# A change to a kernel

A Trainium2 kernel in raw Bass. Each change is traced through the code before it is run; then its result is given, and at the end why.

## The inputs

From the reference program:

~~~python
D_MODEL = 1024
BATCH = 1
SEQ = 256
DEPTH = 1
CHUNK = 64
MEM_LEN = 256
CONV_DIM = D_MODEL
CONV_WIDTH = 3
SB_HEADS = 16
SB_HEAD_DIM = 64
SB_DIM = SB_HEADS * SB_HEAD_DIM
SB_BLOCK = 128
X_HEADS = 4
X_HEAD_DIM = 256
X_DIM = X_HEADS * X_HEAD_DIM
N_BRANCH = 3
D_FF = 4 * D_MODEL
EPS = 1e-6
IN_SPLITS = [CONV_DIM, CONV_DIM, CONV_DIM, SB_DIM, SB_DIM, SB_DIM, X_DIM, N_BRANCH * D_MODEL]
IN_COLS = int(sum(IN_SPLITS))
DEPTH_2 = 2
FOX_HEADS = 8
FOX_HEAD_DIM = 64
FOX_WIDTH = FOX_HEADS * FOX_HEAD_DIM
RET_HEADS = 4
RET_HEAD_DIM = 128
RET_WIDTH = RET_HEADS * RET_HEAD_DIM
MIX_WIDTH = FOX_WIDTH + RET_WIDTH
IN_COLS_2 = 3 * FOX_WIDTH + FOX_HEADS + 4 * RET_WIDTH
D_FF_2 = 4 * D_MODEL
Q_BLOCK = 128
RET_CHUNK = 128
ROPE_BASE = 10000.0
LN_EPS = 1e-5
GN_EPS = 1e-5
DEEPNORM_ALPHA = (2 * DEPTH_2) ** 0.25
DEEPNORM_BETA = (8 * DEPTH_2) ** -0.25
_drawn_inputs = setup_inputs
def setup_inputs(seed=0):
    out = dict(first_inputs(seed))
    for name, value in second_inputs(seed + 1).items():
        if name != "x":
            out[name + "_2"] = value
    return out
def setup_inputs(seed=0):
    import zlib
    import numpy as np
    out = dict(_drawn_inputs(seed))
    spreads = {}
    factors = {'g_mix': 2.689,
     'g_mem': 8.0,
     'q_norm_g': 8.0,
     'k_norm_g': 8.0,
     'g_mlp': 3.034,
     'ret_gn_g_2': 8.0}
    for name, (base, spread) in spreads.items():
        noise = np.random.default_rng([zlib.crc32(name.encode()), seed]).standard_normal(out[name].shape)
        drawn = base * np.exp(spread * noise) if base else spread * noise
        out[name] = __import__('jax').numpy.asarray(drawn.astype(out[name].dtype))
    for name, factor in factors.items():
        out[name] = (out[name] * factor).astype(out[name].dtype)
    return out
~~~

## The kernel

This version passes the check below. Parts that the changes do not touch are left out, as marked.

~~~python
import numpy as np
import concourse.bass as bass
from concourse import mybir
from contextlib import ExitStack
F32 = mybir.dt.float32
F32R = mybir.dt.float32r
ALU = mybir.AluOpType
ACT = mybir.ActivationFunctionType
AX = mybir.AxisListType
P = 128
D = 1024
T = 256
KT = D // P
# ... lines 14 to 19 left out
GATED = {"sb": 36, "x": 44, "conv": 52}
WO1 = 60
# ... lines 22 to 37 left out
class Steps:
    def __init__(self, eng, sem, base=0):
        self.eng, self.sem, self.base, self.n = eng, sem, base, 0
    def mark(self, ins):
        ins.then_inc(self.sem, 1)
        self.n += 1
    def settle(self):
        self.eng.wait_ge(self.sem, self.base + self.n)
def build(nc, mem_t, x_t, x, w1, w2, wf, rows1, rows2, par1, par2, con1, con2, out):
    with ExitStack() as ctx:
        def sb(name, shape, dt=F32):
# ... lines 49 to 51 left out
        raw = sb("raw", [P, 2, HALF])
        w_hi = sb("w_hi", [P, 4, HALF], F32R)
        w_lo = sb("w_lo", [P, 4, HALF], F32R)
        H_hi, H_lo = sb("H_hi", [P, KT, T], F32R), sb("H_lo", [P, KT, T], F32R)
        R_hi, R_lo = sb("R_hi", [P, KT, T], F32R), sb("R_lo", [P, KT, T], F32R)
        Q_hi, Q_lo = sb("Q_hi", [P, KT, T], F32R), sb("Q_lo", [P, KT, T], F32R)
        B1, B2, B3 = (sb(f"B{i}", [P, KT, T]) for i in (1, 2, 3))
        B4 = sb("B4", [P, KT, T + 2])
        B5, B6, B7 = (sb(f"B{i}", [P, KT, T]) for i in (5, 6, 7))
        spb = sb("spb", [P, 2, 2, 384])
        soft = sb("soft", [P, 2, 384])
        staged = sb("staged", [P, 2, 512])
        sqh = sb("sqh", [P, 2, 512])
        rs = sb("rs", [P, 3, T])
        cst = sb("cst", [P, CONSTS1])
        par = sb("par", [P, PARAMS1])
        lpar = sb("lpar", [P, PARAMS2])
        small = sb("small", [P, 4, 16])
        fgate = sb("fgate", [P, 2, 16])
        ident, gt = cst[:, C_ID:C_ID + P], cst[:, C_GT:C_GT + P]
        le_one = cst[:, C_LE:C_LE + 2 * P]
        le, ones = cst[:, C_LE:C_LE + P], cst[:, C_ONE:C_ONE + P]
        past = cst[:, C_PAST:C_PAST + P]
        one_col = cst[:, C_ONE:C_ONE + 1]
        qs, ks = B1, B2
        vs = B3[:, :, :].rearrange("p a t -> p (a t)").rearrange("p (m n) -> p m n", m=2)
# ... lines 78 to 90 stand in the diff
        stats = rs[:, 0, 0:64].rearrange("p (m n) -> p m n", m=2)
        hid_s = spb[:, :, :, :].rearrange("p a b t -> p (a b t)")[:, 0:1024].rearrange(
            "p (a n) -> p a n", a=2)
        fq, fk = B1[:, 0:4, :], B1[:, 4:8, :]
        b3 = B3[:, :, :].rearrange("p a t -> p (a t)")
        fv = b3[:, 0:1024].rearrange("p (m n) -> p m n", m=2)
        rv = b3[:, 1024:2048].rearrange("p (m n) -> p m n", m=2)
        b4 = B4[:, :, :].rearrange("p a t -> p (a t)")
        inner = b4[:, 0:1536].rearrange("p (h n) -> p h n", h=4)
        rott = b4[:, 1536:2048].rearrange("p (h n) -> p h n", h=2)
        rq, rk = B5[:, 0:4, :], B5[:, 4:8, :]
        rg, ro = B6[:, 0:4, :], B6[:, 4:8, :]
        gsq, gr0 = B1[:, 0:4, :], B1[:, 4:8, :]
# ... lines 104 to 114 left out
        fpt = spb[:, 1, :, :]
        gps = ctx.enter_context(nc.psum_tensor("gps", [P, 4, 512], F32))
        aps = ctx.enter_context(nc.psum_tensor("aps", [P, 4, 512], F32))
        raw_loaded = [sem("raw_loaded0"), sem("raw_loaded1")]
        names = """in_loaded0 in_loaded1 mem_loaded x_loaded par_loaded con_loaded lpar_loaded out_stored
            hi_ready lo_ready gemm_done evac act_step dve_step pads
            nsq nsum nvar nlog nrow nt nhi nlo resid acc_ready sqsum rows_loaded
            t_sq t_var t_log t_z t_tr
            up_tr
            staged_free conv_y cv_hi cv_lo
# ... lines 125 to 131 stand in the diff
        block = ctx.enter_context(nc.Block())
        def acc(m, cp):
            return aps[:, 2 * m + cp, :]
        def wo_acc(m, cp):
            return gps[:, ((1, 2), (3, 0))[m][cp], :]
        def chunk(buf, m, j):
            return buf[:, m, 512 * j:512 * (j + 1)]
        def turned(m, j):
            return aps[:, 2 * m + j, :]
        def operand(buf, m, j):
            return buf[:, 4 * j:4 * j + 4, m * P:(m + 1) * P]
        def four(ap):
            return ap.rearrange("p (a t) -> p a t", a=4)
# ... lines 145 to 157 left out
        def _(sp):
            def load(h0, l, src, first=False, n=HALF):
                if not first:
                    sp.wait_ge(s["lo_ready"], h0 + (l - 1))
                sp.dma_start(raw[:, raw_slot(l), 0:n], src).then_inc(raw_loaded[raw_slot(l)], 16)
            for a in range(2):
                sp.dma_start(B6[:, 4 * a:4 * a + 4, :],
                             x_t[a * D // 2:(a + 1) * D // 2].rearrange("(k p) t -> p k t", p=P))\
# ... lines 166 to 168 left out
            load(0, 0, w1[0], first=True)
            load(0, 1, w1[1], first=True)
# ... lines 171 to 173 left out
            with sp.Fori(0, 17) as i:
                for a in range(2):
                    sp.wait_ge(s["lo_ready"], i * 2 + a + 3)
# ... lines 177 to 179 left out
            def load_main(first, last):
                with sp.Fori(first, last) as i:
                    for a in range(2):
                        sp.wait_ge(s["lo_ready"], i * 2 + a + 37)
# ... lines 184 to 186 left out
            sp.dma_start(g_mlp, rows1[0:1, :].to_broadcast([P, D])).then_inc(s["rows_loaded"], 16)
# ... lines 188 to 191 left out
            for ly in range(LAYERS):
                h0 = ly * HALVES2 + HALVES1
                def load_pair(i):
                    for a in range(2):
                        if i == 1:
                            load(h0, LF + a, wf[ly, a], n=32)
                        else:
                            sp.wait_ge(s["lo_ready"], h0 + 2 * i + a - 1)
# ... lines 200 to 218 left out
                with sp.Fori(13, HALVES2 // 2) as i:
                    for a in range(2):
                        sp.wait_ge(s["lo_ready"], i * 2 + (h0 + a - 1))
# ... lines 222 to 233 left out
        def _(act):
            st = Steps(act, s["act_step"])
            def split(h0, l, n=HALF, start=False):
                act.wait_ge(raw_loaded[raw_slot(l)], raw_count(h0, l))
                if not start:
                    act.wait_ge(s["gemm_done"], h0 + (l - 3))
                act.activation(w_hi[:, ring(l), 0:n], raw[:, raw_slot(l), 0:n], ACT.Copy)\
                   .then_inc(s["hi_ready"], 1)
# ... lines 242 to 244 left out
            def bank(l, ringsize=3):
                return gps[:, l % ringsize, :]
            def two(ap):
                return ap.rearrange("p (a t) -> p a t", a=2)
            def evac(dst, src, done, scale=1.0):
                act.wait_ge(s["gemm_done"], done)
                act.activation(dst, src, ACT.Copy, scale=scale).then_inc(s["evac"], 1)
# ... lines 252 to 289 left out
            def up(h, l, uu, par_, a, fresh=False):
                act.wait_ge(s["gemm_done"], h + (l + 1))
                if not fresh:
                    act.wait_ge(s["ffn_sq"], uu - 1)
                act.activation(staged[:, a, :], up_bank(par_, a), ACT.Relu)\
                   .then_inc(s["ffn_relu"], 1)
                act.wait_ge(s["ffn_relu"], uu + 1)
                t0 = 4 * par_ + 2 * a
                act.activation(Q_hi[:, t0:t0 + 2, :], two(staged[:, a, :]), ACT.Square)\
                   .then_inc(s["ffn_hi"], 1)
            def up_relu(h0, l0, ub, m):
                act.wait_ge(s["gemm_done"], h0 + (l0 + m + 1))
                if ub:
                    act.wait_ge(s["ffn_sq"], ub + m - 1)
                act.activation(staged[:, m, :], up_bank(0, m), ACT.Relu).then_inc(s["ffn_relu"], 1)
            def up_hi(n, ub, m):
                act.wait_ge(s["up_tr"], 2 * n + m + 1)
                act.activation(Q_hi[:, 0:4, m * P:(m + 1) * P], four(up_bank(0, m)), ACT.Copy)\
                   .then_inc(s["ffn_hi"], 1)
# ... lines 309 to 336 left out
            def sb_out(i):
                act.wait_ge(s["sb_o"], i + 1)
                act.activation(Q_hi[:, i, :], gps[:, 3, 0:T], ACT.Copy).then_inc(s["sb_ohi"], 1)
# ... lines 340 to 353 left out
            def head_squares(n):
                i = n % 4
                act.wait_ge(s["evac"], (MK + n if n < 4 else XQ + n - 4) + 1)
# ... lines 357 to 363 left out
            def cx_out(h):
                act.wait_ge(s["cx_o"], h + 1)
                act.activation(ox[:, 2 * h:2 * h + 2, :], two(aps[:, 2, :]), ACT.Copy)\
                   .then_inc(s["cx_oe"], 1)
            def cx_copy(h):
# ... lines 369 to 371 left out
                act.activation(xpt, aps[:, 3, :], ACT.Copy).then_inc(s["cx_pt"], 1)
# ... lines 373 to 385 left out
            rms_norm(0, B1, H_hi)
            for l in range(1, 4):
                split(0, l, start=True)
            staged_n = 0
            for h in range(FFN1):
                ps = bank(h)
                if h < SK:
                    i = h - SQ
                    evac(qs[:, 2 * i:2 * i + 2, :], two(ps), h + 1, scale=0.125)
                elif h < SV:
                    i = h - SK
                    evac(ks[:, 2 * i:2 * i + 2, :], two(ps), h + 1)
                elif h < CC:
                    if (h - SV) % 2:
                        for m in range(2):
                            evac(chunk(vs, m, (h - SV) // 2), bank(h - 1 + m), h + 1)
                elif h < CH:
                    i = h - CC
                    evac(u[:, 2 * i:2 * i + 2, 2:T + 2], two(ps), h + 1)
                elif h < MK:
                    if staged_n >= 2:
                        act.wait_ge(s["staged_free"], staged_n - 1)
                    evac(staged[:, staged_n % 2, :], ps, h + 1)
                    staged_n += 1
                elif h < MV or XQ <= h < XQ + 4:
                    i = h - (MK if h < MV else XQ)
                    evac((kx if h < MV else qx)[:, 2 * i:2 * i + 2, :], two(ps), h + 1)
                elif h < XQ:
                    if (h - MV) % 2:
# ... lines 415 to 435 stand in the diff
                        squares(B7, B5, 2 * a, 2 * a + 2, s["nsq"])
                if h == MEM0 + 2:
                    rms_norm(1, B4, R_hi)
                if SB0 <= h <= SB0 + 18 and h % 2 == 0:
                    t = (h - SB0) // 2
                    if t >= 2:
                        sb_out(t - 2)
                    if t < SB_PAIRS:
                        sb_softplus(t)
                    if 1 <= t <= SB_PAIRS:
# ... lines 446 to 452 left out
                if XQ <= h < XQ + 4:
                    i = h - XQ
                    act.wait_ge(s["gemm_done"], XQ)
                    act.wait_ge(s["conv_y"], i + 1)
                    act.activation(R_hi[:, 2 * i:2 * i + 2, :], y[:, 2 * i:2 * i + 2, :], ACT.Copy)\
# ... lines 458 to 467 left out
                if h == GATED["x"] - 1:
                    act.wait_ge(s["gemm_done"], h + 1)
                    for i in range(4):
                        act.activation(Q_hi[:, 2 * i:2 * i + 2, :], ox[:, 2 * i:2 * i + 2, :], ACT.Copy)\
                           .then_inc(s["ox_hi"], 1)
            mlp_norm()
            act.wait_ge(s["staged_free"], staged_n)
            ffn(0, FFN1, 0)
            for m in range(2):
                turn_hi(N_END, m, H_hi)
            split_gates(HALVES1, 0)
            for ly in range(LAYERS):
                h0 = ly * HALVES2 + HALVES1
                e0 = ly * EVACS2 + EVACS1
                def fox_softplus():
                    act.wait_ge(s["f_logit"], ly + 1)
                    fa = small[:, 0, :]
                    st.mark(act.activation(fa, fgate[:, 0, :], ACT.Abs))
                    st.settle()
                    st.mark(act.activation(fa, fa, ACT.Exp, scale=-1.0))
                    st.settle()
                    act.activation(fa, fa, ACT.Ln, bias=one_col).then_inc(s["f_sp"], 1)
                def fox_out(c):
                    act.wait_ge(s["fx_o"], ly * 8 + (2 * c + 2))
                    act.activation(Q_hi[:, c, :], aps[:, 3, 0:T], ACT.Copy).then_inc(s["fx_ohi"], 1)
                def fox_copy(h):
                    act.wait_ge(s["fx_t"], ly * 8 + (h + 1))
                    act.activation(fpt[:, h % 2, :], aps[:, 2, 0:384], ACT.Copy).then_inc(s["fx_pt"], 1)
# ... lines 496 to 503 left out
                for l in range(LWO):
                    ps = bank(l)
# ... lines 506 to 509 left out
                    elif l == LF + 1:
                        act.wait_ge(s["gemm_done"], done)
                        act.activation(gate_rows, gps[0:FOX_HEADS, LF % 3, 0:T], ACT.Copy)\
                           .then_inc(s["evac"], 1)
# ... lines 514 to 530 left out
                    if l == LFQ:
                        act.wait_ge(s["f_cols"], ly + 1)
                        act.activation(fgate[:, 0, :], gps[:, 3, 0:16], ACT.Copy).then_inc(s["f_gate"], 1)
# ... lines 534 to 542 left out
                    if l == LRG + 1:
# ... lines 544 to 548 left out
                        act.wait_ge(s["evac"], e0 + evac_count(l))
                        act.activation(rsig, rg, ACT.Sigmoid).then_inc(s["rg_sig"], 1)
# ... lines 551 to 559 left out
                        for b in range(2):
                            act.wait_ge(s["gn_y"], ly * 2 + (b + 1))
                            act.activation(Q_hi[:, 4 + 2 * b:6 + 2 * b, :], ro[:, 2 * b:2 * b + 2, :],
                                           ACT.Copy).then_inc(s["gn_hi"], 1)
# ... lines 564 to 571 left out
        def _(dve):
            st = Steps(dve, s["dve_step"])
            def split(h0, l, n=HALF):
                dve.wait_ge(s["hi_ready"], h0 + (l + 1))
                dve.tensor_tensor(w_lo[:, ring(l), 0:n], raw[:, raw_slot(l), 0:n],
                                  w_hi[:, ring(l), 0:n].bitcast(F32), ALU.subtract)\
                   .then_inc(s["lo_ready"], 1)
            def two(ap):
                return ap.rearrange("p (a t) -> p a t", a=2)
            def rsqrt(ps, scale, eps, v, r0, a, r, ready, log, count, done, between=None):
                dve.tensor_scalar(v, ps, scale, eps, ALU.mult, ALU.add).then_inc(ready, 1)
# ... lines 583 to 648 left out
            def sum_done(n, m, j, last):
                if m == 0:
                    dve.wait_ge(s["acc_ready"], 2 * n + j + 1)
                else:
                    dve.wait_ge(s["gemm_done"], last - 1 + j)
            def mlp_norm(last):
# ... lines 655 to 657 left out
                def rooted(m):
                    dve.wait_ge(s["t_sq"], 2 * m + 2)
                    st.settle()
                    dve.tensor_scalar(stats[:, m, 14:15], stats[:, m, 20:21], stats[:, m, 21:22],
                                      EPS_RMS, ALU.add, ALU.add).then_inc(s["t_var"], 1)
# ... lines 663 to 677 left out
            def layer_norm(n, out, hi, lo, last):
# ... lines 679 to 690 left out
                def finished(m, j):
                    t = chunk(X, m, j)
                    dve.scalar_tensor_tensor(t, t, stats[:, m, 17:18], b_row[:, 512 * j:512 * (j + 1)],
                                             ALU.mult, ALU.add).then_inc(s["t_z"], 1)
# ... lines 695 to 718 left out
            def up(uu, par_, a):
                t0 = 4 * par_ + 2 * a
                dve.wait_ge(s["ffn_relu"], uu + 1)
                dve.tensor_tensor(hid_s[:, a, :], staged[:, a, :], staged[:, a, :], ALU.mult)\
                   .then_inc(s["ffn_sq"], 1)
                dve.wait_ge(s["ffn_sq"], uu + 1)
                dve.wait_ge(s["ffn_hi"], uu + 1)
                dve.tensor_tensor(Q_lo[:, t0:t0 + 2, :], two(hid_s[:, a, :]),
                                  Q_hi[:, t0:t0 + 2, :].bitcast(F32), ALU.subtract)\
                   .then_inc(s["hidden"], 1)
            def up_square(ub, m):
                dve.wait_ge(s["ffn_relu"], ub + m + 1)
                dve.tensor_tensor(hid_s[:, m, :], staged[:, m, :], staged[:, m, :], ALU.mult)\
                   .then_inc(s["ffn_sq"], 1)
            def up_lo(ub, m):
                dve.wait_ge(s["ffn_hi"], ub + m + 1)
                t = Q_lo[:, 0:4, m * P:(m + 1) * P]
                dve.tensor_tensor(t, four(up_bank(0, m)),
                                  Q_hi[:, 0:4, m * P:(m + 1) * P].bitcast(F32), ALU.subtract)\
                   .then_inc(s["hidden"], 1)
# ... lines 739 to 772 left out
            def sb_out(i):
                dve.wait_ge(s["sb_ohi"], i + 1)
                dve.tensor_tensor(Q_lo[:, i, :], gps[:, 3, 0:T], Q_hi[:, i, :].bitcast(F32),
                                  ALU.subtract).then_inc(s["sb_olo"], 1)
            def sb_parts(i):
# ... lines 778 to 784 left out
                dve.scalar_tensor_tensor(b, z, 0.0, b, ALU.min, ALU.subtract).then_inc(s["sb_lb"], 1)
            def sb_arg(i):
# ... lines 787 to 789 left out
                dve.tensor_tensor(b, b, aps[:, 2:4, 0:384], ALU.subtract).then_inc(s["sb_arg"], 1)
# ... lines 791 to 793 left out
            def head_norm(n):
# ... lines 795 to 803 left out
                for j in range(2):
                    t = dst[:, 2 * i + j, :]
                    ins = dve.scalar_tensor_tensor(t, t, par[:, g + j:g + j + 1], rs[:, 2, :],
                                                   ALU.mult, ALU.mult)
                ins.then_inc(s["hn_norm"], 1)
            def cx_max(h):
                dve.wait_ge(s["cx_s"], h + 1)
                st.mark(dve.tensor_reduce(small[:, 0, 2 * h:2 * h + 2], two(aps[:, h % 2, :]),
                                          AX.X, ALU.max))
                st.settle()
                dve.tensor_scalar(small[:, 1, 2 * h:2 * h + 2], small[:, 0, 2 * h:2 * h + 2],
                                  -1.0 / 16, None, ALU.mult).then_inc(s["cx_max"], 1)
            def cx_scale(h):
                dve.wait_ge(s["cx_exp"], 2 * h + 2)
                st.mark(dve.reciprocal(small[:, 3, 2 * h:2 * h + 2], small[:, 2, 2 * h:2 * h + 2]))
                st.settle()
                for t in range(2):
                    ins = dve.tensor_scalar(xp[:, t, :], xp[:, t, :],
                                            small[:, 3, 2 * h + t:2 * h + t + 1], None, ALU.mult)
# ... lines 823 to 825 left out
            rms_norm(0, B6, B1, H_hi, H_lo, par[:, G_MIX:G_MIX + KT], between=lambda: split(0, 0))
            for l in range(1, 4):
                split(0, l)
            staged_n = 0
            for h in range(FFN1):
# ... lines 831 to 840 left out
                if CH <= h < MK:
                    dve.wait_ge(s["evac"], h + 1)
                    i = (h - CH) % 4
                    sg = two(staged[:, staged_n % 2, :])
                    staged_n += 1
                    if h < CB:
                        t = u[:, 2 * i:2 * i + 2, 2:T + 2]
                        dve.wait_ge(s["pads"], 1)
                        dve.tensor_tensor(t, t, sg, ALU.mult).then_inc(s["staged_free"], 1)
                        dve.wait_ge(s["staged_free"], staged_n)
                        for tap in (2, 1, 0):
                            for k in (2 * i, 2 * i + 1):
                                wc = par[:, CONVW + 8 * tap + k:CONVW + 8 * tap + k + 1]
                                if tap == 2:
                                    ins = dve.tensor_scalar(y[:, k, :], u[:, k, 2:T + 2], wc, None, ALU.mult)
                                else:
                                    ins = dve.scalar_tensor_tensor(y[:, k, :], u[:, k, tap:T + tap], wc,
                                                                   y[:, k, :], ALU.mult, ALU.add)
                            st.mark(ins)
                            st.settle()
# ... lines 861 to 884 stand in the diff
                if h == MEM0 + 2:
                    rms_norm(1, B7, B4, R_hi, R_lo, par[:, G_MEM:G_MEM + KT])
                    dve.wait_ge(s["nlo"], 8)
                    dve.memset(u[:, :, 0:2], 0.0).then_inc(s["pads"], 1)
                if HN0 <= h < HN0 + 8:
                    head_norm(h - HN0)
                if XQ <= h < XQ + 4:
                    i = h - XQ
                    if i == 0:
                        dve.wait_ge(s["staged_free"], 8)
                        dve.sem_inc(s["conv_y"], 4)
                    dve.wait_ge(s["cv_hi"], i + 1)
                    dve.tensor_tensor(R_lo[:, 2 * i:2 * i + 2, :], y[:, 2 * i:2 * i + 2, :],
                                      R_hi[:, 2 * i:2 * i + 2, :].bitcast(F32), ALU.subtract)\
# ... lines 899 to 903 left out
                if h == GATED["x"] - 1:
                    for i in range(4):
                        dve.wait_ge(s["ox_hi"], i + 1)
                        dve.tensor_tensor(Q_lo[:, 2 * i:2 * i + 2, :], ox[:, 2 * i:2 * i + 2, :],
                                          Q_hi[:, 2 * i:2 * i + 2, :].bitcast(F32), ALU.subtract)\
                           .then_inc(s["ox_lo"], 1)
# ... lines 910 to 914 left out
            for m in range(2):
# ... lines 916 to 918 left out
                turn_lo(N_END, m, H_hi, H_lo)
# ... lines 920 to 922 left out
            for ly in range(LAYERS):
# ... lines 924 to 927 left out
                def forget(h):
# ... lines 929 to 931 left out
                    dve.tensor_scalar(m[:, 0:256], le_one, logf[:, h:h + 1], None, ALU.mult)
                    dve.tensor_scalar(m[:, 256:384], le, logf[:, 8 + h:9 + h], None, ALU.mult)\
                       .then_inc(s["f_m"], 1)
                def fox_max(h):
# ... lines 936 to 939 left out
                    dve.tensor_tensor(lg, aps[:, h % 2, 0:384], causal, ALU.add).then_inc(s["fx_l"], 1)
# ... lines 941 to 945 left out
                    dve.tensor_scalar(small[:, 1, 2 * h:2 * h + 2], small[:, 3, 2 * h:2 * h + 2],
                                      -1.0, None, ALU.mult).then_inc(s["fx_max"], 1)
                def fox_scale(h):
# ... lines 949 to 954 left out
                    dve.tensor_scalar(lg[:, 128:384], lg[:, 128:384], small[:, 3, 2 * h + 1:2 * h + 2],
                                      None, ALU.mult).then_inc(s["fx_p"], 1)
                def fox_out(c):
                    dve.wait_ge(s["fx_ohi"], ly * 4 + (c + 1))
                    dve.tensor_tensor(Q_lo[:, c, :], aps[:, 3, 0:T], Q_hi[:, c, :].bitcast(F32),
                                      ALU.subtract).then_inc(s["fx_oe"], 1)
                def rotate(r):
# ... lines 962 to 966 left out
                    dve.tensor_tensor(x, x, rott, ALU.add).then_inc(s["rt_x"], 1)
                for l in range(LWO):
                    if l == LFQ:
# ... lines 970 to 972 left out
                        dve.tensor_tensor(fg, fg, lpar[:, B_F:B_F + 8].unsqueeze(1).to_broadcast([P, 2, 8]),
                                          ALU.add).then_inc(s["f_logit"], 1)
# ... lines 975 to 990 left out
                    if l in (LRG - 1, LRG):
                        for h in ((0,) if l < LRG else (1, 2, 3)):
# ... lines 993 to 995 left out
                            dve.tensor_tensor(inner[:, h, 256:384], sc[:, 256:384], decay[:, h, 0:128],
                                              ALU.mult).then_inc(s["rn_m"], 1)
                    if l <= LRG:
                        split(h0, l + 4)
                    if l == LRG + 1:
                        def centre(b):
                            t = ro[:, 2 * b:2 * b + 2, :]
                            dve.wait_ge(s["gn_mean"], ly * 2 + (b + 1))
                            dve.scalar_tensor_tensor(t, two(aps[:, 2 + b, :]), -1.0 / P, t, ALU.mult,
                                                     ALU.add).then_inc(s["gn_c"], 1)
# ... lines 1006 to 1024 left out
                        def gn_lo(b):
                            dve.wait_ge(s["gn_hi"], ly * 2 + (b + 1))
                            dve.tensor_tensor(Q_lo[:, 4 + 2 * b:6 + 2 * b, :], pair(ro, b),
                                              Q_hi[:, 4 + 2 * b:6 + 2 * b, :].bitcast(F32),
                                              ALU.subtract).then_inc(s["gn_lo"], 1)
                        for b in range(2):
                            dve.wait_ge(s["gn_var"], ly * 2 + (b + 1))
                            dve.tensor_scalar(pair(gv, b), two(aps[:, b, :]), 1.0 / P, EPS_GN,
                                              ALU.mult, ALU.add).then_inc(s["gn_v"], 1)
# ... lines 1034 to 1054 left out
        def _(pe):
# ... lines 1056 to 1075 left out
            def rows_first(h0, l, bank_, op_hi, op_lo, split_count=None):
                pe.wait_ge(s["lo_ready"], h0 + (l + 1))
                if split_count is not None:
                    ins = rows_part(l, bank_, op_hi, op_lo, range(2), range(KT), split_count)
                else:
                    for nt in range(2):
                        ins = rows_part(l, bank_, op_hi, op_lo, (nt,), range(KT))
                ins.then_inc(s["gemm_done"], 1)
            def tokens_part(l, out, m, g, op_hi, op_lo, start=False, stop=False, ks=range(4),
                            hi_ready=None, lo_ready=None):
                r = ring(l)
                rows = slice(m * P, (m + 1) * P)
                if hi_ready is not None:
                    pe.wait_ge(*hi_ready)
# ... lines 1090 to 1094 left out
                if lo_ready is not None:
                    pe.wait_ge(*lo_ready)
# ... lines 1097 to 1101 left out
            def tokens_half(h0, l, g, banks, op_hi, op_lo, second_free=None):
                pe.wait_ge(s["lo_ready"], h0 + (l + 1))
                tokens_part(l, gps[:, banks[0], :], 0, g, op_hi, op_lo, start=(g == 0), stop=(g == 1))
                if second_free is not None:
                    pe.wait_ge(s["evac"], second_free)
                tokens_part(l, gps[:, banks[1], :], 1, g, op_hi, op_lo, start=(g == 0), stop=(g == 1))\
                    .then_inc(s["gemm_done"], 1)
            def turn(n, m, src, ready, count):
                for j in range(2):
                    pe.wait_ge(ready, count + 2 * m + j + 1)
                    for k in range(4):
# ... lines 1113 to 1118 stand in the diff
                    for g in range(2):
                        pe.wait_ge(s["lo_ready"], h0 + (l + g + 1))
                        c = 4 * (n + 2) + 2 * m + g + 1
                        ins = tokens_part(l + g, banks[m], m, g, op_hi, op_lo, start=(g == 0),
                                          stop=(g == 1), hi_ready=(s["nhi"], c), lo_ready=(s["nlo"], c))
                        if m == 1:
                            ins.then_inc(s["gemm_done"], 1)
            def sum_tiles(src, tiles, out, start, stop):
                for k in tiles:
                    ins = pe.matmul(out, ones, src[:, k, 0:T], start=(start and k == tiles[0]),
                                    stop=(stop and k == tiles[-1]))
                return ins
            def ffn(h0, l0, n, src, ready, count):
                ub = 16 * n
                def up(h, l, par_, free_count):
                    for a in range(2):
                        pe.wait_ge(s["ffn_relu"], free_count + a)
                        rows_first(h, l + a, (2 * par_ + a + 1) % 4, R_hi, R_lo)
                def down(h, l, par_, uu, first=False):
                    pe.wait_ge(s["hidden"], uu)
                    for a in range(2):
                        pe.wait_ge(s["lo_ready"], h + (l + a + 1))
                        for m in range(2):
                            ins = tokens_part(l + a, acc(m, a), m, par_, Q_hi, Q_lo, start=first)
                        ins.then_inc(s["gemm_done"], 1)
                def last_down(l, par_, uu):
                    pe.wait_ge(s["hidden"], uu)
                    for m in range(2):
                        for a in range(2):
                            pe.wait_ge(s["lo_ready"], h0 + (l + a + 1))
                            ins = tokens_part(l + a, acc(m, a), m, par_, Q_hi, Q_lo, stop=True)
                            ins.then_inc(s["acc_ready" if m == 0 else "gemm_done"], 1)
                i = n if n == 0 else 2 * n
                tokens_after_norm(h0, l0, i, [up_bank(0, 0), up_bank(0, 1)], R_hi, R_lo, src, ready, count)
                rows_first(h0, l0 + 2, 3, R_hi, R_lo)
                for m in range(2):
                    pe.wait_ge(s["ffn_sq"], ub + m + 1)
                    for k in range(4):
                        ins = pe.transpose(up_bank(0, m)[:, k * P:(k + 1) * P],
                                           hid_s[:, m, k * P:(k + 1) * P], ident)
                    ins.then_inc(s["up_tr"], 1)
                rows_first(h0, l0 + 3, 0, R_hi, R_lo)
                down(h0, l0 + 4, 0, ub + 2, first=True)
# ... lines 1162 to 1218 left out
            def cx_transpose(h):
# ... lines 1220 to 1222 left out
                for m in range(2):
                    for t in range(2):
                        ins = pe.transpose(aps[:, 3, m * T + t * P:m * T + (t + 1) * P],
                                           xp[:, t, m * P:(m + 1) * P], ident)
# ... lines 1227 to 1240 left out
            for h in range(FFN1):
                if 3 <= h < WO1:
                    pe.wait_ge(s["evac"], h - 2)
                if h < SV:
                    rows_first(0, h, h % 3, H_hi, H_lo, (s["nhi"], s["nlo"], 0, (1, 2, 3, 4)) if h == 0 else None)
                elif h < CC:
                    g = (h - SV) % 2
                    tokens_half(0, h, g, ((h - g) % 3, (h - g + 1) % 3), H_hi, H_lo, h - 1 if g == 0 else None)
                elif h < MK or XQ <= h < XQ + 4:
                    rows_first(0, h, h % 3, H_hi, H_lo)
                elif h < MV:
                    rows_first(0, h, h % 3, R_hi, R_lo, (s["nhi"], s["nlo"], 4, (1, 2, 3, 4)) if h == MK else None)
                elif h < XQ:
# ... lines 1254 to 1283 stand in the diff
                    pe.wait_ge(s["sqsum"], 2)
                    sum_tiles(B5, (0, 1), aps[:, 3, 0:T], True, True).then_inc(s["nsum"], 1)
                if SB0 <= h <= SB0 + 18 and h % 2 == 0:
                    t = (h - SB0) // 2
                    if t == 2:
                        pe.wait_ge(s["evac"], CC)
                    if t >= 2:
                        sb_values(t - 2)
                    if t < SB_PAIRS:
                        if t == 0:
                            pe.wait_ge(s["evac"], SV)
# ... lines 1295 to 1307 left out
            pe.wait_ge(s["evac"], EVACS1)
            ffn(0, FFN1, 0, scaled, s["t_z"], 0)
            pe.wait_ge(s["con_loaded"], 16)
            for ly in range(LAYERS):
# ... lines 1312 to 1329 left out
                def fox_transpose(h):
# ... lines 1331 to 1333 left out
                    for c in range(3):
                        ins = pe.transpose(aps[:, 2, c * P:(c + 1) * P],
                                           fl[:, h % 2, c * P:(c + 1) * P], ident)
# ... lines 1337 to 1347 left out
                def rotate(r):
# ... lines 1349 to 1351 left out
                    pe.wait_ge(s["evac"], e0 + (LRQ + r))
# ... lines 1353 to 1372 left out
                def w_out():
                    def half_ready(l):
                        pe.wait_ge(s["lo_ready"], h0 + (l + 1))
                    def free(l):
                        pe.wait_ge(s["evac"], e0 + evac_count(l))
                    half_ready(LWO)
                    free(LRV + 1)
                    tokens_part(LWO, wo_acc(0, 0), 0, 0, Q_hi, Q_lo, start=True, ks=range(3),
                                hi_ready=(s["fx_oe"], ly * 4 + 3))
                    tokens_part(LWO, wo_acc(0, 0), 0, 0, Q_hi, Q_lo, ks=range(3, 4),
                                hi_ready=(s["fx_oe"], ly * 4 + 4))
                    retention_mean(0)
                    retention_mean(1)
                    tokens_part(LWO, wo_acc(1, 0), 1, 0, Q_hi, Q_lo, start=True)\
                        .then_inc(s["gemm_done"], 1)
# ... lines 1388 to 1393 left out
                    tokens_part(LWO + 1, wo_acc(1, 1), 1, 0, Q_hi, Q_lo, start=True)\
                        .then_inc(s["gemm_done"], 1)
                    for b, ks in enumerate((range(0, 2), range(2, 4))):
                        for a in range(2):
                            half_ready(LWO + 2 + a)
                            ins = tokens_part(LWO + 2 + a, wo_acc(0, a), 0, 1, Q_hi, Q_lo, stop=(b == 1), ks=ks,
                                              hi_ready=(s["gn_hi"], ly * 2 + b + 1),
                                              lo_ready=(s["gn_lo"], ly * 2 + b + 1))
                            if b == 1:
                                ins.then_inc(s["acc_ready"], 1)
                    for a in range(2):
                        tokens_part(LWO + 2 + a, wo_acc(1, a), 1, 1, Q_hi, Q_lo, stop=True)\
                            .then_inc(s["gemm_done"], 1)
                pe.wait_ge(s["ffn_relu"], ly * 16 + 16)
                for l in range(LWO):
                    if l == LFQ:
                        pe.wait_ge(s["evac"], e0 + 2)
                    elif l > LFQ and l != LRV + 1:
                        pe.wait_ge(s["evac"], e0 + evac_count(l - 3))
# ... lines 1413 to 1420 left out
                    elif LF <= l < LFQ:
                        pe.wait_ge(s["lo_ready"], h0 + (l + 1))
# ... lines 1423 to 1430 left out
                        ins.then_inc(s["gemm_done"], 1)
# ... lines 1432 to 1437 left out
                    if l == LFQ:
                        pe.wait_ge(s["evac"], e0 + 3)
# ... lines 1440 to 1447 left out
                    if 6 <= l < 14:
                        if l == 6:
                            pe.wait_ge(s["evac"], e0 + LFK)
# ... lines 1451 to 1464 left out
                    if l == LRG + 1:
                        pe.wait_ge(s["evac"], e0 + evac_count(LRV + 1))
                        retention_values(0)
                        retention_values(1)
                w_out()
# ... lines 1470 to 1496 left out
def kernel(**inputs):
# ... lines 1498 to 1500 left out
    def halves(w):
        j = w.shape[1] // 256
        return w.reshape(KT, P, j, 256).transpose(2, 1, 0, 3).reshape(j, P, HALF)
    def deep_halves(w):
        j = w.shape[0] // 512
        return w.reshape(j, 4, P, w.shape[1] // 512, 512).transpose(0, 3, 2, 1, 4).reshape(-1, P, HALF)
    def value_halves(w):
        return np.concatenate([deep_halves(w[:, c:c + 512]) for c in range(0, w.shape[1], 512)])
    def mlp_order(up, down):
        u, d = halves(up), deep_halves(down)
        parts = [value_halves(up[:, 0:512]), u[2:4], d[0:2]]
        for j in range(2, 8):
# ... lines 1513 to 1527 stand in the diff
        w = a["w_in_2"][ly]
        fq, fk = halves(w[:, 0:512]), halves(w[:, 512:1024])
        w2.append(np.concatenate(
            [value_halves(w[:, 1024:1536]), fq[0:1], fk[0:1], fq[1:2], fk[1:2], halves(w[:, 1544:2568]),
             value_halves(w[:, 2568:3080]), halves(w[:, 3080:3592]), deep_halves(a["w_out_2"][ly])]
            + mlp_order(a["w_ff1_2"][ly], a["w_ff2_2"][ly])))
        wf.append(w[:, 1536:1544].reshape(2, 4, P, 8).transpose(0, 2, 1, 3).reshape(2, P, 32))
    w2 = np.concatenate(w2)
    def cols(v):
        return v.reshape(-1, P).T
# ... lines 1538 to 1551 left out
    out = nc.dram_tensor("out", (T, D), F32, kind="ExternalOutput").ap()
    build(nc, *args, out)
    r = run(nc, [arrays], core_ids=[0])
    return np.ascontiguousarray(r.results[0]["out"]).reshape(1, T, D)
~~~

## The check

Each version is built for the chip and then run in the instruction-level simulator with its race detector on. The run must end, and the outputs must be finite and agree with the reference within bounds. A version can fail by a data race, a semaphore race, a deadlock, NaN or inf, wrong values, a read of memory that it has not written, or a refusal by the build. The simulator fills memory that was never written with NaN and refuses most reads of bytes that still belong to an earlier tile.

## Change 1, to the kernel above

~~~diff
--- before.py
+++ after.py
@@ -78,13 +78,13 @@
         u, y = B4, B5
         kx, qx = B6, B7
         vx = B4[:, :, :].rearrange("p a t -> p (a t)")[:, 0:2 * D].rearrange("p (m n) -> p m n", m=2)
-        merged, ox = B1, B3
+        ox = B3
         b5 = B5[:, :, :].rearrange("p a t -> p (a t)")
         xp, xpt = b5[:, 0:512].rearrange("p (m n) -> p m n", m=2), b5[:, 512:1024]
         gate = b5[:, 1024:2048].rearrange("p (m n) -> p m n", m=2)
         X = B2[:, :, :].rearrange("p a t -> p (a t)").rearrange("p (m n) -> p m n", m=2)
         g_mlp = B6[:, 0:4, :].rearrange("p a t -> p (a t)")
-        scaled = B1[:, :, :].rearrange("p a t -> p (a t)").rearrange("p (m n) -> p m n", m=2)
+        merged = scaled = B1[:, :, :].rearrange("p a t -> p (a t)").rearrange("p (m n) -> p m n", m=2)
         dump = b5[:, 0:1024].rearrange("p (a n) -> p a n", a=2)
         ln_rows = [B[:, :, :].rearrange("p a t -> p (a t)").rearrange("p (r n) -> p r n", r=2)
                    for B in (B3, B1)]
@@ -125,7 +125,7 @@
             sb_z sb_sp sb_soft sb_lb sb_t sb_arg sb_e sb_a sb_o sb_ohi sb_olo
             hsq hn_sum hn_var hn_log hn_row hn_norm
             cx_s cx_max cx_exp cx_p cx_t cx_pt cx_o cx_oe ox_hi ox_lo
-            mg mg_hi mg_lo ffn_relu ffn_sq ffn_hi hidden
+            mg mg_tr mg_hi mg_lo ffn_relu ffn_sq ffn_hi hidden
             f_cols f_gate f_logit f_sp f_m fx_s fx_l fx_max fx_e fx_p fx_t fx_pt fx_o fx_ohi fx_oe
             rt_mm rt_x rg_sig rn_s rn_m rn_o rn_oe gn_mean gn_c gn_sq gn_var gn_v gn_log gn_y gn_hi gn_lo""".split()
         s = {n: sem(n) for n in names}
@@ -415,21 +415,24 @@
                         for m in range(2):
                             evac(chunk(vx, m, (h - MV) // 2), bank(h - 1 + m), h + 1)
                 elif h < WO1:
-                    if (h - 36) % 2 == 0:
-                        act.wait_ge(s["gemm_done"], h + 1)
-                        act.wait_ge(s["staged_free"], staged_n - 1)
-                        act.activation(gate[:, staged_n % 2, :], ps, ACT.Sigmoid).then_inc(s["evac"], 1)
-                    else:
-                        act.wait_ge(s["staged_free"], staged_n - 1)
-                        evac(staged[:, staged_n % 2, :], ps, h + 1)
-                        staged_n += 1
-                        if h > GATED["conv"]:
-                            i = (h - GATED["conv"]) // 2
-                            act.wait_ge(s["mg"], i + 1)
-                            act.activation(Q_hi[:, 2 * i:2 * i + 2, :], merged[:, 2 * i:2 * i + 2, :],
-                                           ACT.Copy).then_inc(s["mg_hi"], 1)
+                    if (h - 36) % 4 == 1:
+                        for m in range(2):
+                            act.wait_ge(s["gemm_done"], h + 1)
+                            act.wait_ge(s["staged_free"], staged_n + m - 1)
+                            act.activation(gate[:, m, :], bank(h - 1 + m), ACT.Sigmoid).then_inc(s["evac"], 1)
+                    elif (h - 36) % 4 == 3:
+                        for m in range(2):
+                            act.wait_ge(s["staged_free"], staged_n - 1)
+                            evac(staged[:, m, :], bank(h - 1 + m), h + 1)
+                            staged_n += 1
                 elif h == WO1:
                     act.preload_act_table_set("natural_log_exp_and_others")
+                if h in (GATED["conv"] + 4, WO1):
+                    for m in range(2):
+                        j = int(h == WO1)
+                        act.wait_ge(s["mg_tr"], 2 * j + m + 1)
+                        act.activation(operand(Q_hi, m, j), four(turned(m, j)), ACT.Copy)\
+                           .then_inc(s["mg_hi"], 1)
                 if h == MEM0:
                     act.wait_ge(s["mem_loaded"], 16)
                     for a in range(2):
@@ -861,24 +864,27 @@
                     else:
                         t = y[:, 2 * i:2 * i + 2, :]
                         dve.tensor_tensor(t, t, sg, ALU.mult).then_inc(s["staged_free"], 1)
-                elif 36 <= h < WO1 and (h - 36) % 2 == 1:
-                    i = (h - 36) // 2 % 4
-                    dve.wait_ge(s["evac"], h + 1)
-                    m = merged[:, 2 * i:2 * i + 2, :]
-                    sg, gg = staged[:, staged_n % 2, :], gate[:, staged_n % 2, :]
-                    staged_n += 1
-                    if h < GATED["x"]:
-                        dve.tensor_tensor(m, two(sg), two(gg), ALU.mult).then_inc(s["staged_free"], 1)
-                    else:
-                        st.mark(dve.tensor_tensor(sg, sg, gg, ALU.mult))
-                        st.settle()
-                        dve.tensor_tensor(m, m, two(sg), ALU.add).then_inc(s["staged_free"], 1)
-                    if h > GATED["conv"]:
-                        dve.wait_ge(s["staged_free"], staged_n)
-                        dve.sem_inc(s["mg"], 1)
-                        dve.wait_ge(s["mg_hi"], i + 1)
-                        dve.tensor_tensor(Q_lo[:, 2 * i:2 * i + 2, :], m,
-                                          Q_hi[:, 2 * i:2 * i + 2, :].bitcast(F32), ALU.subtract)\
+                elif 36 <= h < WO1 and (h - 36) % 4 == 3:
+                    for m in range(2):
+                        dve.wait_ge(s["evac"], h + m)
+                        t = chunk(merged, m, (h - 36) // 4 % 2)
+                        sg, gg = staged[:, m, :], gate[:, m, :]
+                        staged_n += 1
+                        if h < GATED["x"]:
+                            dve.tensor_tensor(t, sg, gg, ALU.mult).then_inc(s["staged_free"], 1)
+                        else:
+                            st.mark(dve.tensor_tensor(sg, sg, gg, ALU.mult))
+                            st.settle()
+                            dve.tensor_tensor(t, t, sg, ALU.add).then_inc(s["staged_free"], 1)
+                            if h > GATED["conv"]:
+                                dve.wait_ge(s["staged_free"], staged_n)
+                                dve.sem_inc(s["mg"], 1)
+                if h in (GATED["conv"] + 4, WO1):
+                    for m in range(2):
+                        j = int(h == WO1)
+                        dve.wait_ge(s["mg_hi"], 2 * j + m + 1)
+                        dve.tensor_tensor(operand(Q_lo, m, j), four(turned(m, j)),
+                                          operand(Q_hi, m, j).bitcast(F32), ALU.subtract)\
                            .then_inc(s["mg_lo"], 1)
                 if h == MEM0:
                     square_sums(4)
@@ -1113,6 +1119,12 @@
                         ins = pe.transpose(turned(m, j)[:, k * P:(k + 1) * P],
                                            chunk(src, m, j)[:, k * P:(k + 1) * P], ident)
                     ins.then_inc(s["t_tr"], 1)
+            def turn_merged(j, m):
+                pe.wait_ge(s["mg"], 2 * j + m + 1)
+                for k in range(4):
+                    ins = pe.transpose(turned(m, j)[:, k * P:(k + 1) * P],
+                                       chunk(merged, m, j)[:, k * P:(k + 1) * P], ident)
+                ins.then_inc(s["mg_tr"], 1)
             def tokens_after_norm(h0, l, n, banks, op_hi, op_lo, src, ready, count):
                 for m in range(2):
                     turn(n, m, src, ready, count)
@@ -1254,30 +1266,42 @@
                     g = (h - MV) % 2
                     tokens_half(0, h, g, ((h - g) % 3, (h - g + 1) % 3), R_hi, R_lo, h - 1 if g == 0 else None)
                 elif h < WO1:
-                    if (h - 36) % 2 == 0:
-                        rows_first(0, h, h % 3, H_hi, H_lo)
-                    elif h < GATED["x"]:
-                        if h == GATED["sb"] + 1:
+                    g, first = (h - 36) % 2, GATED["conv"] + 2
+                    banks = ((h - g) % 3, (h - g + 1) % 3)
+                    second_free = h - 1 if g == 0 else None
+                    if (h - 36) % 4 < 2:
+                        tokens_half(0, h, g, banks, H_hi, H_lo, second_free)
+                    elif h < GATED["conv"]:
+                        if h == GATED["sb"] + 2:
                             pe.wait_ge(s["sb_olo"], SB_PAIRS)
-                        rows_first(0, h, h % 3, Q_hi, Q_lo)
-                    elif h < GATED["conv"]:
-                        rows_first(0, h, h % 3, Q_hi, Q_lo, (s["ox_hi"], s["ox_lo"], 0, (1, 2, 3, 4)) if h == GATED["x"] + 1 else None)
+                        if h == GATED["x"] + 2:
+                            pe.wait_ge(s["ox_lo"], 2)
+                        if h == GATED["x"] + 3:
+                            pe.wait_ge(s["ox_lo"], 4)
+                        tokens_half(0, h, g, banks, Q_hi, Q_lo, second_free)
                     else:
-                        if h == GATED["conv"] + 1:
+                        if h == first:
                             pe.wait_ge(s["cv_lo"], 4)
-                        rows_first(0, h, h % 3, R_hi, R_lo)
+                        tokens_half(0, h, g, banks, R_hi, R_lo, second_free)
+                    if h == GATED["conv"] + 4:
+                        turn_merged(0, 0)
+                        turn_merged(0, 1)
                 elif h < WO1 + 2:
                     pe.wait_ge(s["lo_ready"], h + 1)
                     for m in range(2):
+                        c = m + 1 if h == WO1 else m + 3
                         ins = tokens_part(h, acc(m, h - WO1), m, 0, Q_hi, Q_lo, start=True,
-                                          hi_ready=(s["mg_hi"], 2), lo_ready=(s["mg_lo"], 2))
-                    ins.then_inc(s["gemm_done"], 1)
+                                          hi_ready=(s["mg_lo"], c))
+                        if m == 1:
+                            ins.then_inc(s["gemm_done"], 1)
+                        if h == WO1:
+                            turn_merged(1, m)
                 elif h == WO1 + 2:
                     for m in range(2):
                         for a in range(2):
                             pe.wait_ge(s["lo_ready"], h + a + 1)
                             ins = tokens_part(h + a, acc(m, a), m, 1, Q_hi, Q_lo, stop=True,
-                                              hi_ready=(s["mg_hi"], 4), lo_ready=(s["mg_lo"], 4))
+                                              hi_ready=(s["mg_hi"], m + 3), lo_ready=(s["mg_lo"], m + 3))
                             ins.then_inc(s["acc_ready" if m == 0 else "gemm_done"], 1)
                 if h == MEM0 + 2:
                     pe.wait_ge(s["nrow"], 1)
@@ -1513,15 +1537,16 @@
             parts += [u[2 * j:2 * j + 2], d[2 * j - 2:2 * j]]
         return parts + [d[14:16]]
     def pairs(g, w):
-        return [x[i:i + 1] for i in range(4) for x in (g, w)]
+        return [value_halves(x[:, c:c + 512]) for c in (0, 512) for x in (g, w)]
     win, kv = a["w_in"][0], a["w_mem_kv"][0]
-    col = [halves(win[:, i * D:(i + 1) * D]) for i in range(10)]
-    c_h, c_b, c_c, sq, sk, sv, xq, g0, g1, g2 = col
+    col = [halves(win[:, i * D:(i + 1) * D]) for i in range(7)]
+    c_h, c_b, c_c, sq, sk, sv, xq = col
+    g0, g1, g2 = (win[:, i * D:(i + 1) * D] for i in (7, 8, 9))
     w1 = np.concatenate(
         [sq, sk, value_halves(win[:, 5 * D:6 * D]), c_c, c_h, c_b, halves(kv[:, :D]),
          value_halves(kv[:, D:]), xq]
-        + pairs(g1, halves(a["w_sb_out"][0])) + pairs(g2, halves(a["w_x_out"][0]))
-        + pairs(g0, halves(a["w_conv_out"][0])) + [deep_halves(a["w_out"][0])]
+        + pairs(g1, a["w_sb_out"][0]) + pairs(g2, a["w_x_out"][0])
+        + pairs(g0, a["w_conv_out"][0]) + [deep_halves(a["w_out"][0])]
         + mlp_order(a["w_up"][0], a["w_down"][0]))
     w2, wf = [], []
     for ly in range(LAYERS):
~~~

### Trace

1. Hunks in order.
   - Views: `merged` moves from B1 as `[P,KT,T]` to the token-major view shared with `scaled`. `ox` stays B3.
   - Names: `mg_tr` is new.
   - ACT, h 36..59: gate and product banks are evacuated in pairs into `gate[:, m]` and `staged[:, m]`. At h = 56 and 60, `turned` banks are copied to `Q_hi`, counted by `mg_hi`.
   - DVE: the merge runs at `(h - 36) % 4 == 3` on `chunk(merged, m, j)`. `Q_lo` is made at 56 and 60.
   - PE: `turn_merged` transposes into aps. The 24 halves use `tokens_half`. W_out waits are rewritten, with two turns inside h = 60.
   - Host: gate and output weights go through `value_halves` in 512-column groups.

2. Does weight order match the schedule? Each of the four `value_halves` in `pairs` gives two K-halves, so a branch has 8 halves as before. From 36: gate at 36,37, output weight at 38,39, gate at 40,41, weight at 42,43. PE uses H when `(h - 36) % 4 < 2`, otherwise Q or R. g = 0 is even h and covers K tiles 0..3; g = 1 covers 4..7. g1, g2, g0 are column groups 8, 9, 7, as before. This agrees.

3. gps ring, bank by bank.
   - h=36: banks 0 and 1. Bank 0 last held h=33 (top wait `evac` >= 34). Bank 1 last held h=34 (`second_free` 35).
   - h=38: banks 2 and 0. Bank 2 held h=35, needing 36 = h-2. Bank 0 held the first gate token tile, evac number 37 = h-1.
   - h=40: banks 1 and 2, needing 38 and 39, again h-2 and h-1.
   - h=58: banks 1 and 2. The same arithmetic gives 56 and 57.
   
   ACT reads `bank(h - 1 + m)` at odd h, which are PE's two banks, after `gemm_done` h+1. Each h still gives one `gemm_done` and each pair of halves two `evac`, so `EVACS1` keeps its meaning. The start/stop groups own separate banks, so no `first_mm` clears another open group.

4. Slots of `staged` and `gate`. `staged_n` is 8 at h=36.
   - h=37: the gate waits are `staged_free` 7 and 8.
   - h=39: waits 7 and 8, evac numbers 39 and 40. DVE waits `evac` 39 and 40, and the in-order ACT has then finished gates 37 and 38. `staged_free` becomes 9, 10.
   - h=41: waits 9 and 10, exactly the reads of `gate[:,0]` and `gate[:,1]`.
   - h=47: product, `st.settle()`, then the add into `t`. The write of `t` at 39 signalled 9 or 10, ACT waited on those before evac 41 and 42, and DVE waits for a later `evac`.
   - h=55 ends at 18, h=59 at 20. The final `act.wait_ge(s["staged_free"], staged_n)` sees 20, equal to the actual count.

5. B1 takes a new layout; can a write at h=39 strike a query still being read? `chunk(merged,1,0)` covers tiles 4,5. DVE's write follows evac 40, hence `gemm_done` 40. The Trainium skill's TensorE page states that matmuls complete in program order, so earlier PE reads of `qs` are finished. Later `scaled` writes follow `acc_ready` or `gemm_done`, after the transposes on that queue.

6. Does gate writing outrun an old reader of B5? `gate` is b5 1024:2048, tiles 4..7, which also held `y`. DVE reads y tiles 6,7 for `R_lo` at h=35. The second gate slot is written at ACT h=37, where the old code wrote it at h=38. `staged_free` 8 came before those reads, and `gemm_done` 38 needs `lo_ready` 38, which alone does not cover the h=35 subtraction. The lines that run head norms and cross attention around h=35..37 on ACT and PE are left out. A `cx_max` or `hn_var` wait issued in DVE iteration 36 and consumed before this gate would order it; the printed lines show neither its presence nor its absence. This stays open and is not a demonstrated race.

7. Operands for the branches.
   - h=38 waits `sb_olo` for all pairs.
   - h=46 waits `ox_lo` 2, tiles 0..3, for g=0. h=47 waits 4, tiles 4..7.
   - h=54 waits `cv_lo` 4.
   
   `Q_hi` for ox is written after `gemm_done` 44, past the last sb use at 43. PE 44 and 45 use H and need only evac 42 to 43, so ACT and DVE reach the ox work without a cycle.

8. First turn.
   - DVE h=55: after `staged_free` 17 and 18 it raises `mg` to 1, 2.
   - PE h=56: runs its half, waits `mg` 1 and 2, and writes aps 0 and 2. Cross attention's use of them ended before ox, and PE has waited `ox_lo` 4.
   - ACT h=56: waits `mg_tr` 1, 2 and writes `Q_hi[:, 0:4]`. It already waited `gemm_done` 56, beyond the x products at 51.
   - DVE waits `mg_hi` 1, 2, then reads the same bank. ACT may be on bank 2 while DVE is on bank 0, so there is no same-bank collision.
   
   Shapes: `four(turned)` and `operand` are both `[P,4,128]`. Transposing 128 tokens by 128 columns gives columns on partitions, in tile order k. The DVE subtraction has one PSUM input and writes SBUF.

9. W_out, where accumulators share banks with turned data.
   - h=60, m=0: passing `mg_lo` 1 as `hi_ready` makes PE wait until DVE, and ACT before it, has left aps 0, then it starts there. `turn_merged(1, 0)` waits `mg` 3 and writes aps 1.
   - m=1: waits `mg_lo` 2, starts aps 2, raises `gemm_done` to 61, then turns into aps 3 after `mg` 4.
   - ACT h=60 waits `mg_tr` 3, 4 and writes `Q_hi[:, 4:8]`. DVE follows on `mg_hi` 3, 4.
   - h=61: c is 3 and 4, so aps 1 and 3 are overwritten only after `mg_lo` 3 and 4.
   - h=62: waits 3 and 4 on both counts before K tiles 4..7.
   
   `Q_hi` tiles 0..3 read at h=60 are disjoint from the tiles ACT writes.

10. Is there a cycle? `mg` 3, 4 need DVE 59, then ACT evac 59, 60, then PE 59. `mg_lo` 1, 2 need DVE 56, ACT 56, PE 56. PE 60 depends only on these and `lo_ready` 61. The split of half 64 needs `gemm_done` 61, which PE raises before its last turn. The printed waits point backwards. The split calls in this loop are left out; either placement within an iteration leaves the chain acyclic.

11. Weighing: counts, banks, layout and weight order close. The riskiest new access is the h=60 start onto turned banks, closed by `hi_ready=(s["mg_lo"], c)`. The remaining doubt is step 6, the earlier second gate slot over y, where a data race would be the failure. The forecast is that the version passes.

Verdict before the run: it passes the check (chance of passing: 80 in 100).

### Result

The version passed the check. It also gave the right result on a Trainium2 chip.

## Why change 1 passed

A near version failed with a data race:

~~~text
PsumBankConflict: PSUM bank conflict (core 0): Activation READ(aps) and the earlier PE WRITE(aps) both use PSUM bank 5, partitions 0-31, and nothing orders them: the earlier instruction is PE instruction #2320 and engine Activation is only synchronized with PE instructions through #2312.
Prior Instruction I-6006 :  PE Matmult out=[dt.float32@aps_set+512:[[2048, 128], [1, 512]]] in=[dt.float32r@w_lo_set+2560:[[8192, 128], [1, 512]], dt.float32r@Q_hi_set+256:[[2048, 128], [1, 128]]] start_tensor_calc=False stop_tensor_calc=False tile_size=(128, 128) tile_position=(0, 0) 
[cut]
~~~

From that version to this one:

~~~diff
--- before.py
+++ after.py
@@ -1120,11 +1120,10 @@
                                            chunk(src, m, j)[:, k * P:(k + 1) * P], ident)
                     ins.then_inc(s["t_tr"], 1)
-            def turn_merged(j):
-                for m in range(2):
-                    pe.wait_ge(s["mg"], 2 * j + m + 1)
-                    for k in range(4):
-                        ins = pe.transpose(turned(m, j)[:, k * P:(k + 1) * P],
-                                           chunk(merged, m, j)[:, k * P:(k + 1) * P], ident)
-                    ins.then_inc(s["mg_tr"], 1)
+            def turn_merged(j, m):
+                pe.wait_ge(s["mg"], 2 * j + m + 1)
+                for k in range(4):
+                    ins = pe.transpose(turned(m, j)[:, k * P:(k + 1) * P],
+                                       chunk(merged, m, j)[:, k * P:(k + 1) * P], ident)
+                ins.then_inc(s["mg_tr"], 1)
             def tokens_after_norm(h0, l, n, banks, op_hi, op_lo, src, ready, count):
                 for m in range(2):
@@ -1286,13 +1285,16 @@
                         tokens_half(0, h, g, banks, R_hi, R_lo, second_free)
                     if h == GATED["conv"] + 4:
-                        turn_merged(0)
+                        turn_merged(0, 0)
+                        turn_merged(0, 1)
                 elif h < WO1 + 2:
                     pe.wait_ge(s["lo_ready"], h + 1)
                     for m in range(2):
+                        c = m + 1 if h == WO1 else m + 3
                         ins = tokens_part(h, acc(m, h - WO1), m, 0, Q_hi, Q_lo, start=True,
-                                          hi_ready=(s["mg_hi"], m + 1), lo_ready=(s["mg_lo"], m + 1))
-                    ins.then_inc(s["gemm_done"], 1)
-                    if h == WO1:
-                        turn_merged(1)
+                                          hi_ready=(s["mg_lo"], c))
+                        if m == 1:
+                            ins.then_inc(s["gemm_done"], 1)
+                        if h == WO1:
+                            turn_merged(1, m)
                 elif h == WO1 + 2:
                     for m in range(2):
~~~

It could break most easily in W_out, because `turned(m, j)` and `acc(m, j)` are the same bank, `aps[:, 2 * m + j, :]`. At h=61, m=0, PE starts an accumulation in `aps[:, 1, :]`, which `turn_merged(1, 0)` has just filled. ACT reads that bank after `mg_tr` 3, and DVE reads it after `mg_hi` 3. PE is held by `c = m + 1 if h == WO1 else m + 3` with `hi_ready=(s["mg_lo"], c)`. The wait on `mg_lo` 3 therefore covers DVE's read, and ACT's before it.

The near version waited `mg_hi` and `mg_lo` at `m + 1` at h=61 as well, counts the first turn had already met. Its message fits: the PE write at `aps_set+512` is `acc(0, 1)`, offset `w_lo_set+2560` lies in ring slot 1 (61 modulo 4), and `Q_hi_set+256` is tile 1 of m=0. The ACT read is likely the copy of `turned(0, 1)`.

The deciding rule is in the message and on the PSUM page: accesses by two engines to one bank and quadrant must be ordered.

The trace in hindsight. The forecast was right. Step 9 decided it: "overwritten only after `mg_lo` 3 and 4" names the exact wait the near version lacked, and its start at h=60 on `mg_lo` 1 is also right. Recounting the ring banks, `staged_free` ending at 20, and the evac numbers 37 to 60 agrees with the code. Step 6 left one doubt, the second gate slot written over y tiles 6 and 7 at h=37. The pass shows the simulator found no unordered pair there, but the ordering line is not printed. Steps 5, 6, 8 and 10 rest partly on left-out lines: later `scaled` writers, attention work and split placement.

To carry over. When transposed data and a following accumulation share a PSUM bank, check that the accumulation's first matmul waits for the last reader's count for that very bank, and recount that number for each column group rather than per token tile alone.
